# A change to a kernel

A Trainium2 kernel in Tile for eight cores. Each change is traced through the code before it is run; then its result is given, and at the end why.

## The inputs

From the reference program:

~~~python
D_MODEL = 1024
BATCH = 1
SEQ = 256
DEPTH = 2
MEM_LEN = 256
EPS = 1e-6
SB_HEADS = 8
SB_HEAD_DIM = 64
SB_WIDTH = SB_HEADS * SB_HEAD_DIM
SB_BLOCK = 128
GLA_HEADS = 4
GLA_DK = 64
GLA_DV = 128
GLA_KW = GLA_HEADS * GLA_DK
GLA_VW = GLA_HEADS * GLA_DV
GLA_GATE_RANK = 16
GLA_GATE_TAU = 16.0
GLA_CHUNK = 64
CA_HEADS = 4
CA_HEAD_DIM = 128
CA_WIDTH = CA_HEADS * CA_HEAD_DIM
N_BRANCH = 3
IN_SPLITS = (SB_WIDTH, SB_WIDTH, SB_WIDTH, GLA_KW, GLA_KW, GLA_VW, GLA_GATE_RANK, GLA_VW, CA_WIDTH, N_BRANCH * D_MODEL)
IN_WIDTH = 3 * SB_WIDTH + 2 * GLA_KW + 2 * GLA_VW + GLA_GATE_RANK + CA_WIDTH + N_BRANCH * D_MODEL
D_FF = 2816
N_EXPERTS = 8
TOP_K = 2
D_FF_EXPERT = 3584
N_DENSE = (DEPTH + 1) // 2
N_MOE = DEPTH // 2
kernel_name = 'hybrid_sb_gla_memxattn_moe_trunk'
_drawn_inputs = setup_float32
def setup_float32(seed: int = 0) -> dict:
    key = jax.random.key(0)
    ks = jax.random.split(key, 24)
    f32 = jnp.float32
    L = DEPTH
    def nrm(k, shape, fan_in):
        return jax.random.normal(k, shape, f32) * (fan_in ** -0.5)
    def gain(k, shape):
        return 1.0 + 0.1 * jax.random.normal(k, shape, f32)
    return {
        'x': jax.random.normal(ks[0], (BATCH, SEQ, D_MODEL), f32),
        'mem': jax.random.normal(ks[1], (BATCH, MEM_LEN, D_MODEL), f32),
        'mix_norm_g': gain(ks[2], (L, D_MODEL)),
        'w_in': nrm(ks[3], (L, D_MODEL, IN_WIDTH), D_MODEL),
        'sb_q_g': gain(ks[4], (L, SB_HEAD_DIM)),
        'sb_k_g': gain(ks[5], (L, SB_HEAD_DIM)),
        'gla_a_up': nrm(ks[6], (L, GLA_GATE_RANK, GLA_KW), GLA_GATE_RANK),
        'gla_a_b': 0.1 * jax.random.normal(ks[7], (L, GLA_KW), f32),
        'gla_o_g': gain(ks[8], (L, GLA_DV)),
        'ca_q_g': gain(ks[9], (L, CA_HEAD_DIM)),
        'ca_k_g': gain(ks[10], (L, CA_HEAD_DIM)),
        'mem_norm_g': gain(ks[11], (L, D_MODEL)),
        'w_mem_kv': nrm(ks[12], (L, D_MODEL, 2 * CA_WIDTH), D_MODEL),
        'w_br_sb': nrm(ks[13], (L, SB_WIDTH, D_MODEL), SB_WIDTH),
        'w_br_gla': nrm(ks[14], (L, GLA_VW, D_MODEL), GLA_VW),
        'w_br_ca': nrm(ks[15], (L, CA_WIDTH, D_MODEL), CA_WIDTH),
        'w_out': nrm(ks[16], (L, D_MODEL, D_MODEL), D_MODEL),
        'ffn_norm_g': gain(ks[17], (L, D_MODEL)),
        'ff_w_gate_up': nrm(ks[18], (N_DENSE, D_MODEL, 2 * D_FF), D_MODEL),
        'ff_w_down': nrm(ks[19], (N_DENSE, D_FF, D_MODEL), D_FF),
        'moe_w_router': nrm(ks[20], (N_MOE, D_MODEL, N_EXPERTS), D_MODEL),
        'moe_w_gate_up': nrm(ks[21], (N_MOE, N_EXPERTS, D_MODEL, 2 * D_FF_EXPERT), D_MODEL),
        'moe_w_down': nrm(ks[22], (N_MOE, N_EXPERTS, D_FF_EXPERT, D_MODEL), D_FF_EXPERT),
    }
def setup_float32(seed=0):
    import zlib
    import numpy as np
    out = dict(_drawn_inputs(seed))
    spreads = {}
    factors = {'ca_q_g': 2.844}
    for name, (base, spread) in spreads.items():
        noise = np.random.default_rng([zlib.crc32(name.encode()), seed]).standard_normal(out[name].shape)
        drawn = base * np.exp(spread * noise) if base else spread * noise
        out[name] = __import__('jax').numpy.asarray(drawn.astype(out[name].dtype))
    for name, factor in factors.items():
        out[name] = (out[name] * factor).astype(out[name].dtype)
    return out
def setup_inputs():
    return {k: jnp.asarray(v).astype(jnp.bfloat16) for k, v in setup_float32(0).items()}
~~~

## The kernel

This version passes the check below. Parts that the changes do not touch are left out, as marked.

~~~python
import ml_dtypes
import numpy as np
import concourse.bass as bass
import concourse.tile as tile
from concourse import mybir
F32 = mybir.dt.float32
BF = mybir.dt.bfloat16
ACT = mybir.ActivationFunctionType
OP = mybir.AluOpType
AX = mybir.AxisListType
ALL8 = ("core_a", "core_b", "hbm")
GROUPS = [list(range(8))]
EPS = 1e-6
CAP = 96
def input_shard_spec():
    return {
        "w_br_sb": (None, None, ALL8),
        "w_br_gla": (None, None, ALL8),
        "w_br_ca": (None, None, ALL8),
        "w_out": (None, ALL8, None),
        "ff_w_down": (None, ALL8, None),
        "moe_w_gate_up": (None, ALL8, None, None),
        "moe_w_down": (None, ALL8, None, None),
    }
CB = {}
# ... lines 26 to 41 left out
    for n, (name, _) in enumerate(parts):
        CB[name] = n * 128
    return np.concatenate([p for _, p in parts], axis=1).astype(ml_dtypes.bfloat16)
def _const_f():
    i = np.arange(128)
    t = np.arange(256)
    scan = np.broadcast_to((t % 64 != 0) * 1.0, (128, 256))
    iota = np.broadcast_to(t * 1.0, (128, 256))
    identf = (i[:, None] == i[None, :]) * 1.0
    sign = np.where(i < 64, 1 / 16.0, -1 / 16.0)[:, None]
    lay = [scan, iota, sign, np.zeros((128, 7)), identf]
    return np.concatenate(lay, axis=1).astype(np.float32)
def kernel(tc, ins, outs):
    nc = tc.nc
    out = outs[0]
    pid = nc.sync.partition_id()
# ... lines 58 to 61 left out
    def table(name):
        t = nc.scalar.preload_act_table_set(name)
        for i in tab[1]:
            tc.add_manual_dep(t.ins, i.ins.name, order, reason="function table order")
        tab[0], tab[1] = t, []
    def act(*a, **k):
        i = nc.scalar.activation(*a, **k)
        tc.add_manual_dep(i.ins, tab[0].ins.name, order, reason="function table order")
        tab[1].append(i)
        return i
# ... lines 72 to 74 left out
    cbd = nc.inline_tensor(_const_bf(), name="cbf")
    cfd = nc.inline_tensor(_const_f(), name="cff")
    sb = tc.sbuf_pool(name="sb", bufs=1)
    P = sb.__enter__()
    bigm = tc.sbuf_pool(name="big", bufs=1)
    BIG = bigm.__enter__()
    SLOT = 14336
    def slot(i, shape, dt, name, off=0):
        return BIG.tile(shape, dt, name=name, offset=i * SLOT + off)
    wcur = [0]
    woff = {}
    def T_at(shape, dt, key, name):
        n = int(np.prod(shape[1:])) * (4 if dt == F32 else 2)
        n = (n + 63) // 64 * 64
        if key not in woff:
            woff[key] = wcur[0]
            wcur[0] += n
            assert wcur[0] <= 2 * SLOT, wcur[0]
        return BIG.tile(shape, dt, name=name, offset=10 * SLOT + woff[key])
    psm = tc.psum_pool(name="ps", bufs=8)
    PS = psm.__enter__()
    def ps(shape, dtype=F32):
        return PS.tile(shape, dtype, tag="ps", name="psb")
    def ps512(n=512):
        return ps([128, n])
    xt = slot(4, [128, 2, 1024], BF, "xt")
    memt = slot(4, [128, 2, 1024], BF, "memt", 4096)
    for a in range(2):
        nc.scalar.dma_start(out=xt[:, a, :], in_=ins["x"][0, a * 128:a * 128 + 128, :])
    cb = P.tile([128, 1408], BF, name="cb")
    nc.scalar.dma_start(out=cb[:], in_=cbd[:, :])
    cf = P.tile([128, 648], F32, name="cf")
    nc.scalar.dma_start(out=cf[:], in_=cfd[:, :])
    def C(name, rows=128, base=0):
        return cb[base:base + rows, CB[name]:CB[name] + 128]
    scanm = cf[:, 0:256]
    iota = cf[:, 256:512]
    signc = cf[:, 512:513]
    identf = cf[:, 520:648]
    prow = P.tile([64, 128], BF, name="prow")
    nc.vector.memset(prow[:], 0.0)
    nc.gpsimd.dma_start(out=prow[0:16, :], in_=ins["mix_norm_g"][:, :].rearrange("l (k p) -> (l k) p", p=128))
    nc.gpsimd.dma_start(out=prow[16:32, :], in_=ins["mem_norm_g"][:, :].rearrange("l (k p) -> (l k) p", p=128))
    nc.gpsimd.dma_start(out=prow[32:48, :], in_=ins["ffn_norm_g"][:, :].rearrange("l (k p) -> (l k) p", p=128))
    nc.gpsimd.dma_start(out=prow[48:50, :], in_=ins["ca_q_g"][:, :])
    nc.gpsimd.dma_start(out=prow[50:52, :], in_=ins["ca_k_g"][:, :])
# ... lines 121 to 124 left out
    prow2 = P.tile([32, 128], BF, name="prow2")
# ... lines 126 to 129 left out
    aup = P.tile([16, 2, 128], BF, name="aup")
# ... lines 131 to 133 left out
    w_in = ins["w_in"]
    oth = h4 * 128 + (1 - pid % 2) * 64
    WM = 656
    def dma(eng, out, in_, after=None):
        d = eng.dma_start(out=out, in_=in_)
        if after is not None:
            tc.add_manual_dep(d.ins, after.ins.name, mybir.DependencyInfo(mybir.DependencyClass.Sync, mybir.DependencyReason.DATA),
                              reason="keeps bulk loads off the DMA queues until an exchange is out")
        return d
    def multi(l, c0, c1, n, off, w):
        return w_in[l, :, c0:c1].rearrange("(k p) (s c) -> p k s c", p=128, s=n)[:, :, :, bass.ds(off, w)]
    def view(t, n):
        return t.rearrange("p k (s c) -> p k s c", s=n)
    def kpc(ap):
        return ap.rearrange("(k p) c -> p k c", p=128)
    def load_win(l, ws, after=None):
        win = slot(ws, [128, 8, WM], BF, f"win{l}")
        for s in range(3):
            dma(nc.sync, win[:, :, s * 64:s * 64 + 64], kpc(w_in[l, :, bass.ds(s * 512 + pid * 64, 64)]), after)
        for s in range(2):
            dma(nc.sync, win[:, :, 320 + s * 64:384 + s * 64], kpc(w_in[l, :, bass.ds(1536 + s * 256 + h4 * 64, 64)]), after)
        dma(nc.sync, win[:, :, 576:640], kpc(w_in[l, :, bass.ds(2576 + pid * 64, 64)]), after)
        dma(nc.sync, win[:, :, 640:656], kpc(w_in[l, :, 2560:2576]), after)
        dma(nc.sync, win[:, :, 448:576], kpc(w_in[l, :, bass.ds(3088 + h4 * 128, 128)]), after)
        dma(nc.sync, win[:, :, 192:256], kpc(w_in[l, :, bass.ds(2048 + pid * 64, 64)]), after)
        dma(nc.sync, win[:, :, 256:320], kpc(w_in[l, :, bass.ds(2048 + oth, 64)]), after)
        return win
    class Blob:
        def __init__(self, l, cs):
            blob = slot(cs, [128, 7168], BF, f"blob{l}")
            self.l = l
            self.wmem = blob[:, 0:1536].rearrange("p (k c) -> p k c", k=8)
            self.wg = blob[:, 1536:4608].rearrange("p (b k c) -> p b k c", b=3, k=8)
            self.wbr = blob[:, 4608:6144].rearrange("p (g b c) -> p g b c", g=3, b=4)
            self.wo = blob[:, 6144:7168]
        def load_mem(self, after=None):
            dma(nc.sync, self.wmem[:, :, 0:128], kpc(ins["w_mem_kv"][self.l, :, bass.ds(h4 * 128, 128)]), after)
            dma(nc.sync, self.wmem[:, :, 128:192], kpc(ins["w_mem_kv"][self.l, :, bass.ds(512 + pid * 64, 64)]), after)
        def load_gates(self, after=None):
            for b in range(3):
                dma(nc.sync, self.wg[:, b], kpc(w_in[self.l, :, bass.ds(3600 + b * 1024 + pid * 128, 128)]), after)
        def load_out(self, after=None):
            for g, nm in enumerate(["w_br_sb", "w_br_gla", "w_br_ca"]):
                dma(nc.sync, self.wbr[:, g], ins[nm][self.l].rearrange("(q b) n -> q b n", b=4), after)
            dma(nc.sync, self.wo, ins["w_out"][self.l], after)
    UNITS = [2, 2, 3]
# ... lines 180 to 190 left out
    def piece_gu(u, part):
        base, off, n, j = gu[u]
        if u not in guw:
            guw[u] = slot(base, [128, 8, 2, n * 128], BF, f"gu{u}", off)
        return guw[u][:, :, part, :], kpc(ins["moe_w_gate_up"][0, 0, :, part * 3584 + j * 128:part * 3584 + (j + n) * 128])
    def piece_dn(k, a, b):
        if k not in dnw:
            dnw[k] = slot(8 + k, [128, 7, 1024], BF, f"dn{k}")
        return dnw[k][:, a:b, :], ins["moe_w_down"][0, 0, (k * 7 + a) * 128:(k * 7 + b) * 128, :].rearrange("(j p) d -> p j d", p=128)
# ... lines 200 to 202 left out
    for k in range(4):
        for a, b in [(0, 2), (2, 4), (4, 6), (6, 7)]:
            pieces.append((piece_dn, (k, a, b)))
    def moe_load(n, after=None):
        for _ in range(n):
            f, args = pieces.pop(0)
            o, i = f(*args)
            dma(nc.sync, o, i, after)
    win0 = load_win(0, 0)
    xo = slot(4, [32, 1024], BF, "xo", 12288)
    nc.sync.dma_start(out=xo[:], in_=ins["x"][0, bass.ds(pid * 32, 32), :])
    nc.sync.dma_start(out=memt[:], in_=ins["mem"][0].rearrange("(a p) d -> p a d", p=128))
    B0 = Blob(0, 1)
    B1 = Blob(1, 9)
    B0.load_mem()
# ... lines 218 to 220 left out
    ffd = slot(3, [128, 3, 1024], BF, "ffd")
    def load_ff(after):
        for hh in range(2):
            dma(nc.sync, ffgu[:, :, hh * 352:hh * 352 + 352], kpc(ins["ff_w_gate_up"][0, :, bass.ds(hh * 2816 + pid * 352, 352)]), after)
        dma(nc.sync, ffd[:, 0:2, :], ins["ff_w_down"][0, 0:256, :].rearrange("(j p) d -> p j d", p=128), after)
        dma(nc.sync, ffd[0:96, 2, :], ins["ff_w_down"][0, 256:352, :], after)
    moe_load(2)
    B1.load_mem()
    wr_b = P.tile([128, 8, 8], BF, name="wrb")
    nc.gpsimd.dma_start(out=wr_b[:], in_=ins["moe_w_router"][0].rearrange("(k p) e -> p k e", p=128))
    wr = P.tile([128, 8, 8], F32, name="wr")
    nc.vector.tensor_copy(wr[:], wr_b[:])
    pps = ps([128, 64], BF)
    nc.tensor.transpose(pps[:], prow[:], C("ident", 64)[:, 0:64])
    prm = P.tile([128, 64], F32, name="prm")
    nc.vector.tensor_copy(prm[:], pps[:])
    pps2 = ps([128, 32], BF)
    nc.tensor.transpose(pps2[:], prow2[:], C("ident", 32)[:, 0:32])
    prm2 = P.tile([128, 32], F32, name="prm2")
    nc.vector.tensor_copy(prm2[:], pps2[:])
    epsc = P.tile([128, 1], F32, name="epsc")
    nc.vector.memset(epsc[:], EPS)
    qg = P.tile([128, 8], F32, name="qg")
    nc.vector.memset(qg[:], 1.0)
    nc.vector.tensor_copy(qg[:, 0:2], prm[:, 52:54])
    nc.vector.tensor_scalar(qg[0:64, 0:2], prm[0:64, 52:54], 0.125, None, OP.mult)
    nc.vector.tensor_scalar(qg[:, 2:4], prm[:, 48:50], 128.0 ** -0.5, None, OP.mult)
    def rsqrt(o, i, scale=1.0):
        act(o, i, ACT.Ln, bias=epsc[0:o.shape[0], :], scale=scale)
        act(o, o, ACT.Exp, scale=-0.5)
    def rownorm_tm(src, nm):
        ss = P.tile([128, 2], F32, name=f"ss_{nm}")
        junk = slot(5, [128, 1024], BF, f"junk_{nm}", 8192)
        for a in range(2):
            act(junk[:], src[:, a, :], ACT.Square, accum_out=ss[:, a:a + 1])
        rs = P.tile([128, 2], F32, name=f"rs_{nm}")
        rsqrt(rs[:], ss[:], 1.0 / 1024)
        dst = slot(4, [128, 2, 1024], BF, f"n_{nm}", 8192)
        for a in range(2):
            nc.vector.tensor_scalar(dst[:, a, :], src[:, a, :], rs[:, a:a + 1], None, OP.mult)
        return dst
    def transpose_tm(src, dsts):
        for k2 in range(4):
            pt = ps([128, 2, 256], BF)
            for kk in range(2):
                for a in range(2):
                    k = k2 * 2 + kk
                    nc.tensor.transpose(pt[:, kk, a * 128:a * 128 + 128], src[:, a, k * 128:k * 128 + 128], C("ident"))
            for n, (d, g) in enumerate(dsts):
                for kk in range(2):
                    k = k2 * 2 + kk
                    if g is None:
                        nc.vector.tensor_copy(d[:, k, :], pt[:, kk, :])
                    elif (k + n) % 2 == 0:
                        nc.vector.tensor_scalar(d[:, k, :], pt[:, kk, :], g(k), None, OP.mult)
                    else:
                        act(d[:, k, :], pt[:, kk, :], ACT.Copy, scale=g(k))
    def exchange(dst, src, **kw):
        dst_ap = dst[:]
        src = src if isinstance(src, bass.AP) else src[:]
        with tc.collective(replica_groups=GROUPS, shared_outs=[dst_ap], sems=1) as cc:
            (r,) = cc.sems
            inc = cc.remote_dma_broadcast_einops(dst_ap, src, remote_sem=r, **kw)
            cc.wait_inc(r, inc, acquire=[dst_ap])
    xn = rownorm_tm(xt, "x")
    hT0 = P.tile([128, 8, 256], BF, name="hT0", tag="hT")
    transpose_tm(xn, [(hT0, lambda k: prm[:, k:k + 1])])
    memkv = {}
    def norm_cols(pt, ones, n, gain, dst, nm, parts=None):
        sq = P.tile([128, n], BF, name=f"sq_{nm}", tag="sq")
        act(sq[:], pt, ACT.Square)
        pv = ps([128, n])
        nc.tensor.matmul(pv[:], ones, sq[:], start=True, stop=True)
        rs = P.tile([128, n], F32, name=f"rsq_{nm}", tag="rsq")
        rsqrt(rs[:], pv[:])
        for o, a, b in dst:
            nc.vector.scalar_tensor_tensor(o, pt[a:b], gain[a:b], rs[a:b, :], OP.mult, OP.mult)
    xres = P.tile([128, 8, 32], F32, name="xres")
    mT = [slot(5, [128, 8, 256], BF, f"mT{l}", l * 4096) for l in range(2)]
    def mem_and_residual():
        px = ps([128, 8, 32], BF)
        for k in range(8):
            nc.tensor.transpose(px[:, k, :], xo[:, k * 128:k * 128 + 128], C("ident", 32)[:, 0:32])
        nc.vector.tensor_copy(xres[:], px[:])
        mn = rownorm_tm(memt, "m")
        transpose_tm(mn, [(mT[l], (lambda l: (lambda k: prm[:, 16 + l * 8 + k:17 + l * 8 + k]))(l)) for l in range(2)])
    def mem_kv(l):
        wmem = (B0, B1)[l].wmem
        pk = ps512(256)
        for k in range(8):
            nc.tensor.matmul(pk[:], wmem[:, k, 0:128], mT[l][:, k, :], start=k == 0, stop=k == 7)
        kc = P.tile([128, 256], BF, name=f"kc{l}")
        norm_cols(pk[:], C("o128"), 256, prm[:, 50 + l:51 + l], [(kc[:], 0, 128)], f"kc{l}")
        pv = ps([128, 2, 64])
        for a in range(2):
            for k in range(8):
                nc.tensor.matmul(pv[:, a, :], mT[l][:, k, a * 128:a * 128 + 128], wmem[:, k, 128:192], start=k == 0, stop=k == 7)
        mv = P.tile([128, 2, 64], BF, name=f"mv{l}")
        nc.vector.tensor_copy(mv[:], pv[:])
        memkv[l] = (kc, mv)
    def mixer(l, hT, win, B, hook_o, hook_y):
        wg, wbr, wo = B.wg, B.wbr, B.wo
        T = lambda shape, dt, nm: T_at(shape, dt, nm, f"{nm}_{l}")
        def proj(o, m):
            p = ps512(256)
            for k in range(8):
                nc.tensor.matmul(p[0:m, :], win[:, k, o:o + m], hT(k), start=k == 0, stop=k == 7)
            return p
        p_sb = proj(0, 128)
        p_ra = proj(576, 80)
        p_g = proj(320, 128)
        p_ca = proj(448, 128)
        vt = T([128, 2, 192], BF, "vt")
        p_v = ps([128, 2, 192])
        for a in range(2):
            for k in range(8):
                nc.tensor.matmul(p_v[:, a, :], hT(k, a), win[:, k, 128:320], start=k == 0, stop=k == 7)
        if l == 0:
            mem_and_residual()
            mem_kv(0)
        kc, mv = memkv[l]
        qT = T([64, 256], BF, "qT")
        kT = T([64, 256], BF, "kT")
        norm_cols(p_sb[:], C("bd64"), 256, qg[:, l:l + 1], [(qT[:], 0, 64), (kT[:], 64, 128)], f"sb{l}")
        nc.vector.tensor_copy(vt[:], p_v[:])
        z = ps([128, 384])
        nc.tensor.matmul(z[:, 0:256], kT[:, 0:128], qT[:, :], start=True, stop=False, skip_group_check=True)
        nc.tensor.matmul(z[:, 256:384], kT[:, 128:256], qT[:, 128:256], start=False, stop=False, skip_group_check=True)
        nc.tensor.matmul(z[:, 0:128], C("ident"), C("maskb"), start=False, stop=False, skip_group_check=True)
        nc.tensor.matmul(z[:, 256:384], C("ident"), C("maskb"), start=False, stop=True, skip_group_check=True)
        za = T([128, 384], F32, "za")
        act(za[:], z[:], ACT.Abs)
        act(za[:], za[:], ACT.Exp, scale=-1.0)
        act(za[:], za[:], ACT.Ln, bias=1.0)
        sp = T([128, 384], BF, "sp")
        nc.vector.scalar_tensor_tensor(sp[:], z[:], 0.0, za[:], OP.max, OP.add)
        nc.tensor.matmul(z[:, 0:256], C("nuincl"), sp[:, 0:256], start=False, stop=False, skip_group_check=True)
        nc.tensor.matmul(z[:, 128:256], C("nones"), sp[:, 256:384], start=False, stop=False, skip_group_check=True)
        nc.tensor.matmul(z[:, 256:384], C("nuincl"), sp[:, 256:384], start=False, stop=True, skip_group_check=True)
        wT = T([128, 384], BF, "wT")
        act(wT[:], z[:], ACT.Exp)
        po = ps512(256)
        nc.tensor.matmul(po[0:64, :], vt[:, 0, 0:64], wT[:, 0:256], start=True, stop=False, skip_group_check=True)
        nc.tensor.matmul(po[0:64, 128:256], vt[:, 1, 0:64], wT[:, 256:384], start=False, stop=True, skip_group_check=True)
        osend = T([64, 3, 256], BF, "osend")
        nc.vector.tensor_copy(osend[:, 0, :], po[0:64, :])
        gaT = T([16, 256], BF, "gaT")
        nc.vector.tensor_copy(gaT[:], p_ra[64:80, :])
        p_la = ps512(256)
        nc.tensor.matmul(p_la[:], aup[:, l, :], gaT[:], start=True, stop=True)
        ab = prm2[:, l:l + 1]
        t1 = T([128, 256], F32, "t1")
        act(t1[:], p_la[:], ACT.Abs, bias=ab)
        act(t1[:], t1[:], ACT.Exp, scale=-1.0)
        act(t1[:], t1[:], ACT.Ln, bias=1.0)
        t2 = T([128, 256], F32, "t2")
        nc.vector.tensor_scalar(t2[:], p_la[:], ab, 0.0, OP.add, OP.min)
        nc.vector.tensor_tensor(t2[:], t2[:], t1[:], OP.subtract)
        cum = T([128, 256], F32, "cum")
        nc.vector.tensor_tensor_scan(cum[:], scanm, t2[:], 0.0, OP.mult, OP.add)
        Ex = T([128, 256], F32, "Ex")
        act(Ex[:], cum[:], ACT.Exp, scale=signc)
        qd = T([64, 256], BF, "qd")
        ki = T([64, 256], BF, "ki")
        nc.vector.scalar_tensor_tensor(qd[:], p_g[0:64, :], 0.125, Ex[0:64, :], OP.mult, OP.mult)
        nc.vector.tensor_tensor(ki[:], p_g[64:128, :], Ex[64:128, :], OP.mult)
        p_kt = ps([128, 2, 64], BF)
        for a in range(2):
            nc.tensor.transpose(p_kt[:, a, :], ki[:, a * 128:a * 128 + 128], C("ident", 64)[:, 0:64])
        kit = T([128, 2, 64], BF, "kit")
        act(kit[:], p_kt[:], ACT.Copy)
        p_s = ps([128, 2, 128])
        for a in range(2):
            nc.tensor.matmul(p_s[:, a, :], ki[:, a * 128:a * 128 + 128], qd[:, a * 128:a * 128 + 128], start=True, stop=True)
        scT = T([128, 2, 128], BF, "scT")
        for a in range(2):
            nc.vector.tensor_tensor(scT[:, a, :], p_s[:, a, :], C("glam"), OP.mult)
        p_kvs = [ps([64, 2, 128]), ps([64, 1, 128])]
        for n in range(3):
            a, b = n // 2, (n % 2) * 64
            nc.tensor.matmul(p_kvs[n % 2][:, n // 2, :], kit[b:b + 64, a, :], vt[b:b + 64, a, 64:192], start=True, stop=True)
        kvd = T([64, 3, 128], F32, "kvd")
        st = T([64, 3, 128], BF, "st")
        for n in range(3):
            act(kvd[:, n, :], p_kvs[n % 2][:, n // 2, :], ACT.Copy, scale=Ex[0:64, 64 * n + 63:64 * n + 64])
        for n in range(1, 3):
            nc.vector.scalar_tensor_tensor(kvd[:, n, :], kvd[:, n - 1, :], Ex[0:64, 64 * n + 63:64 * n + 64], kvd[:, n, :], OP.mult, OP.add)
        nc.vector.tensor_copy(st[:], kvd[:])
        p_o = ps512(256)
        for a in range(2):
            nc.tensor.matmul(p_o[:, a * 128:a * 128 + 128], vt[:, a, 64:192], scT[:, a, :], start=a == 0, stop=False, skip_group_check=True)
        for n in range(1, 4):
            nc.tensor.matmul(p_o[:, n * 64:n * 64 + 64], st[:, n - 1, :], qd[:, n * 64:n * 64 + 64], start=False, stop=n == 3, skip_group_check=True)
        gsq = T([128, 256], BF, "gsq")
        act(gsq[:], p_o[:], ACT.Square)
        p_gs = ps512(256)
        nc.tensor.matmul(p_gs[:], C("o128"), gsq[:], start=True, stop=True)
        grs = T([64, 256], F32, "grs")
        act(grs[:], p_gs[0:64, :], ACT.Ln, bias=epsc[0:64, :])
        er = T([64, 256], F32, "er")
        act(er[:], p_ra[0:64, :], ACT.Exp, scale=-1.0)
        act(er[:], er[:], ACT.Ln, bias=1.0)
        nc.vector.scalar_tensor_tensor(er[:], grs[:], 0.5, er[:], OP.mult, OP.add)
        sr = T([64, 256], F32, "sr")
        act(sr[:], er[:], ACT.Exp, scale=-1.0)
        nc.vector.scalar_tensor_tensor(sr[:], p_ra[0:64, :], prm2[0:64, 2 + l:3 + l], sr[:], OP.mult, OP.mult)
        nc.vector.tensor_tensor(osend[:, 1, :], p_o[0:64, :], sr[:], OP.mult)
        qc = T([128, 256], BF, "qc")
        norm_cols(p_ca[:], C("o128"), 256, qg[:, 2 + l:3 + l], [(qc[:], 0, 128)], f"ca{l}")
        p_sc = ps([128, 2, 256])
        for a in range(2):
            nc.tensor.matmul(p_sc[:, a, :], qc[:, a * 128:a * 128 + 128], kc[:], start=True, stop=True)
        mx = T([128, 2], F32, "mx")
        nc.vector.tensor_reduce(mx[:], p_sc[:], AX.X, OP.max, negate=True)
        pe = T([128, 2, 256], BF, "pe")
        sm = T([128, 2], F32, "sm")
        for a in range(2):
            act(pe[:, a, :], p_sc[:, a, :], ACT.Exp, bias=mx[:, a:a + 1], accum_out=sm[:, a:a + 1])
        nc.vector.reciprocal(sm[:], sm[:])
        for a in range(2):
            nc.vector.tensor_scalar(pe[:, a, :], pe[:, a, :], sm[:, a:a + 1], None, OP.mult)
        p_pt = ps([128, 2, 256], BF)
        for m in range(2):
            for a in range(2):
                nc.tensor.transpose(p_pt[:, m, a * 128:a * 128 + 128], pe[:, a, m * 128:m * 128 + 128], C("ident"))
        pT = T([128, 2, 256], BF, "pT")
        nc.vector.tensor_copy(pT[:], p_pt[:])
        p_oc = ps512(256)
        for m in range(2):
            nc.tensor.matmul(p_oc[0:64, :], mv[:, m, :], pT[:, m, :], start=m == 0, stop=m == 1)
        anc = act(osend[:, 2, :], p_oc[0:64, :], ACT.Copy)
        orecv = P.tile([128, 4, 3, 256], BF, name=f"orecv{l}", tag="hd")
        exchange(orecv, osend, repeat="R (a b) g t -> S (R a) b g t", sizes={"b": 4})
        hook_o(anc)
        sg = T([128, 3, 256], F32, "sg")
        for b in range(3):
            p = ps512(256)
            for k in range(8):
                nc.tensor.matmul(p[:], wg[:, b, k, :], hT(k), start=k == 0, stop=k == 7)
            act(sg[:, b, :], p[:], ACT.Exp, scale=-1.0)
        act(sg[:], sg[:], ACT.Ln, bias=1.0)
        act(sg[:], sg[:], ACT.Exp, scale=-1.0)
        mrg = T([128, 256], F32, "mrg")
        mrgb = T([128, 256], BF, "mrgb")
        tmp = T([128, 256], F32, "tmpm")
        for i, g in enumerate([1, 2, 0]):
            p = ps512(256)
            for b in range(4):
                nc.tensor.matmul(p[:], wbr[:, g, b, :], orecv[:, b, g, :], start=b == 0, stop=b == 3)
            if i == 0:
                nc.vector.tensor_tensor(mrg[:], sg[:, g, :], p[:], OP.mult)
            else:
                nc.vector.tensor_tensor(tmp[:], sg[:, g, :], p[:], OP.mult)
                nc.vector.tensor_tensor(mrgb[:] if i == 2 else mrg[:], mrg[:], tmp[:], OP.add)
        ysend = P.tile([128, 8, 8, 32], BF, name=f"ys_m{l}", tag="ysend")
        for m2 in range(4):
            p = ps([128, 2, 256])
            for mm in range(2):
                m = m2 * 2 + mm
                nc.tensor.matmul(p[:, mm, :], wo[:, m * 128:m * 128 + 128], mrgb[:], start=True, stop=True)
            anc = evac_y(ysend, p, m2)
        yrecv = P.tile([128, 8, 256], BF, name=f"yr_m{l}", tag="yrecv")
        exchange_y(yrecv, ysend)
        hook_y(anc)
        return yrecv
    def evac_y(ysend, p, m2):
        dst = ysend[:, :, 2 * m2:2 * m2 + 2, :].rearrange("p s m t -> p m s t")
        src = p[:].rearrange("p m (s t) -> p m s t", s=8)
        if m2 % 2 == 0:
            for mm in range(2):
                nc.vector.tensor_copy(dst[:, mm], src[:, mm])
        else:
            for mm in range(2):
                i = act(dst[:, mm], src[:, mm], ACT.Copy)
            return i
    def exchange_y(yrecv, ysend):
        with tc.collective(replica_groups=GROUPS, shared_outs=[yrecv[:]], sems=1) as cc:
            (r,) = cc.sems
            inc = cc.remote_dma_broadcast_einops(yrecv[:], ysend[:].rearrange("p s m t -> p s (m t)"), remote_sem=r,
                                                 rearrange="R p S f -> S p R f")
            cc.wait_inc(r, inc, acquire=[yrecv[:]])
    last = [None]
    def add_and_norm(yrecv, gcol, nm, want_f32=False):
        p = ps512(256)
        for r in range(8):
            nc.tensor.matmul(p[:], C("ident"), yrecv[:, r, :], start=r == 0, stop=r == 7)
        nc.vector.tensor_tensor(xres[:], xres[:], p[:].rearrange("p (k t) -> p k t", k=8), OP.add)
        sq = P.tile([128, 8, 32], BF, name=f"hsq_{nm}", tag="hsq")
        act(sq[:], xres[:], ACT.Square)
        xg = P.tile([128, 8, 32], F32, name=f"xg_{nm}", tag="xg")
        nc.vector.tensor_tensor(xg[:], xres[:], prm[:, gcol:gcol + 8].unsqueeze(2).to_broadcast([128, 8, 32]), OP.mult)
        pm = ps([128, 32])
        for k in range(8):
            nc.tensor.matmul(pm[:], C("o1024"), sq[:, k, :], start=k == 0, stop=k == 7)
        rs = P.tile([128, 32], F32, name=f"hrs_{nm}", tag="hrs")
        rsqrt(rs[:], pm[:])
        h = P.tile([128, 8, 32], BF, name=f"h_{nm}", tag="hloc")
        rsb = rs[:].unsqueeze(1).to_broadcast([128, 8, 32])
        if want_f32:
            nc.vector.tensor_tensor(xg[:], xg[:], rsb, OP.mult)
            act(h[:], xg[:], ACT.Copy)
            return h, xg
        last[0] = nc.vector.tensor_tensor(h[:], xg[:], rsb, OP.mult)
        return h
    def gather_h(h, nm, contig=False):
        hr = P.tile([128, 8, 256], BF, name=f"hr_{nm}", tag="hT")
        exchange(hr, h[:].rearrange("p k t -> p (k t)"), repeat="R p f -> S p R f")
        v = hr[:].rearrange("p r (k t) -> p r k t", k=8)
        if contig:
            hc = P.tile([128, 8, 256], BF, name=f"hc_{nm}", tag="ysend")
            for a in range(2):
                for q in range(4):
                    r = a * 4 + q
                    nc.gpsimd.tensor_copy(hc[:, :, r * 32:r * 32 + 32], v[:, r])
        def f(k, a=None):
            return v[:, :, k, :] if a is None else hc[:, k, a * 128:a * 128 + 128]
        return f
    def hT0f(k, a=None):
        return hT0[:, k, :] if a is None else hT0[:, k, a * 128:a * 128 + 128]
    def silu_mul(dst, pg, pu, n, w, nm):
        e = P.tile([128, 288], F32, name=f"e_{nm}", tag="silu_e", bufs=2)
        act(e[0:n, 0:w], pg, ACT.Silu)
        nc.vector.tensor_tensor(dst, e[0:n, 0:w], pu, OP.mult)
# ... lines 544 to 546 left out
    hT = gather_h(h2, "f0")
# ... lines 548 to 558 left out
    ys = P.tile([128, 8, 8, 32], BF, name="ys_f0", tag="ysend")
    for m2 in range(4):
        p = ps([128, 2, 256])
        for mm in range(2):
            m = m2 * 2 + mm
            for j in range(3):
                n = 128 if j < 2 else 96
                nc.tensor.matmul(p[:, mm, :], ffd[0:n, j, m * 128:m * 128 + 128], hid[0:n, j, :], start=j == 0, stop=j == 2)
        anc = evac_y(ys, p, m2)
    table("natural_log_exp_and_others")
    yr = P.tile([128, 8, 256], BF, name="yr_f0", tag="yrecv")
    exchange_y(yr, ys)
    B1.load_gates(anc)
    mem_kv(1)
    h1 = add_and_norm(yr, 8, "m1")
    hT = gather_h(h1, "m1", True)
    B1.load_out(last[0])
    moe_load(7, last[0])
    yr = mixer(1, hT, win1, B1, lambda a: moe_load(4, a), lambda a: moe_load(3, a))
    h2, h2f = add_and_norm(yr, 40, "f1", want_f32=True)
    plg = ps([32, 8])
    for k in range(8):
        nc.tensor.matmul(plg[:], h2f[:, k, :], wr[:, k, :], start=k == 0, stop=k == 7)
    lg = P.tile([32, 8], F32, name="lg")
    nc.vector.tensor_copy(lg[:], plg[:])
    top = P.tile([32, 8], F32, name="top")
    nc.vector.max(top[:], lg[:])
    nm1 = P.tile([32, 1], F32, name="nm1")
    nc.vector.tensor_scalar(nm1[:], top[:, 0:1], -1.0, None, OP.mult)
    el = P.tile([32, 8], F32, name="el")
    act(el[:], lg[:], ACT.Exp, bias=nm1[:])
    es = P.tile([32, 1], F32, name="es")
    em = P.tile([32, 8], F32, name="em")
    nc.vector.scalar_tensor_tensor(em[:], lg[:], top[:, 1:2], el[:], OP.is_ge, OP.mult, accum_out=es[:])
    nc.vector.reciprocal(es[:], es[:])
    hs = P.tile([32, 1032], BF, name="hs", tag="hs")
# ... lines 595 to 598 left out
            nc.tensor.transpose(pt[:, kk, :], h2[:, hf * 4 + kk, :], C("ident"))
# ... lines 600 to 604 left out
    hg = P.tile([128, 2, 1032], BF, name="hgr", tag="yrecv")
    exchange(hg, hs, repeat="R (a b) f -> S (R a) b f", sizes={"b": 2})
    moe_load(len(pieces), anc)
    cmb = P.tile([128, 2], F32, name="cmb")
    nc.vector.tensor_copy(cmb[:], hg[:, :, bass.ds(1024 + pidv, 1)].rearrange("p a b -> p (a b)"))
    mk = P.tile([128, 2], F32, name="mk")
    nc.vector.tensor_scalar(mk[:], cmb[:], 0.0, None, OP.is_gt)
    mkb = P.tile([128, 2], BF, name="mkb")
# ... lines 613 to 616 left out
    pos = P.tile([128, 2], F32, name="pos")
    nc.vector.tensor_copy(pos[:], pp[:])
    def moe_block(base, cap, nm):
        pm = P.tile([128, 2, cap], BF, name=f"pm_{nm}", tag="pm")
        pw = P.tile([128, 2, cap], BF, name=f"pw_{nm}", tag="pw")
# ... lines 622 to 624 left out
        hgT = P.tile([128, 8, cap], BF, name=f"hgT_{nm}", tag="hgT")
# ... lines 626 to 637 left out
            nc.tensor.transpose(pwp[:, b, :], pw[:, b, :], C("ident"))
        pwT = P.tile([cap, 2, 128], BF, name=f"pwT_{nm}", tag="pwT")
        nc.vector.tensor_copy(pwT[:], pwp[:])
        hd = P.tile([128, 28, cap], BF, name=f"hd_{nm}", tag="hd")
        for u in range(12):
            base, off, n, j = gu[u]
            pg = ps([128, n, cap])
            pu = ps([128, n, cap])
            for part, dst in enumerate((pg, pu)):
                for jj in range(n):
                    for k in range(8):
                        nc.tensor.matmul(dst[:, jj, :], guw[u][:, k, part, jj * 128:jj * 128 + 128], hgT[:, k, :], start=k == 0, stop=k == 7)
            silu_mul(hd[:, j:j + n, :].rearrange("p a b -> p (a b)"), pg[:].rearrange("p a b -> p (a b)"),
                     pu[:].rearrange("p a b -> p (a b)"), 128, n * cap, f"{nm}{u}")
        y = P.tile([cap, 1024], BF, name=f"y_{nm}", tag="hs")
        py = [ps([cap, 512]) for _ in range(2)]
        for j in range(28):
            for hf in range(2):
                nc.tensor.matmul(py[hf][:], hd[:, j, :], dnw[j // 7][:, j % 7, hf * 512:hf * 512 + 512], start=j == 0, stop=j == 27)
        nc.vector.tensor_copy(y[:, 0:512], py[0][:])
        act(y[:, 512:1024], py[1][:], ACT.Copy)
        res = []
        for hf in range(2):
            for b in range(2):
                p = ps512()
                nc.tensor.matmul(p[:], pwT[:, b, :], y[:, hf * 512:hf * 512 + 512], start=True, stop=True)
                res.append((hf, b, p))
        return res
    yt = P.tile([128, 2, 1024], BF, name="yt", tag="ysend")
    for hf, b, p in moe_block(0, CAP, "a"):
# ... lines 668 to 671 left out
    yr = P.tile([128, 2, 1024], BF, name="ytr", tag="yrecv")
    exchange(yr, yt, rearrange="R (S p) b f -> S (R p) b f")
    oo = P.tile([32, 1024], BF, name="oo", tag="hs")
    pfin = [ps([32, 512]) for _ in range(2)]
    for hf in range(2):
        for kk in range(4):
            nc.tensor.matmul(pfin[hf][:, kk * 128:kk * 128 + 128], xres[:, hf * 4 + kk, :], identf, start=kk == 0, stop=False, skip_group_check=True)
    for hf in range(2):
        p = pfin[hf]
        for b in range(2):
            nc.tensor.matmul(p[:], cb[:, CB["sel"] + 32 * b:CB["sel"] + 32 * b + 32], yr[:, b, hf * 512:hf * 512 + 512], start=False, stop=b == 1, skip_group_check=True)
        if hf == 0:
            nc.vector.tensor_copy(oo[:, 0:512], p[:])
        else:
            act(oo[:, 512:1024], p[:], ACT.Copy)
    of = P.tile([128, 2, 1024], BF, name="of", tag="hT")
    exchange(of, oo, repeat="R (a b) f -> S (R a) b f", sizes={"b": 2})
# ... lines 689 to 694 left out
~~~

## The check

Each version is built for the chip and then run in the instruction-level simulator with its race detector on. The run must end, and the outputs must be finite and agree with the reference within bounds. A version can fail by a data race, a semaphore race, a deadlock, NaN or inf, wrong values, a read of memory that it has not written, or a refusal by the build. The simulator fills memory that was never written with NaN and refuses most reads of bytes that still belong to an earlier tile. Tile gives a tile its slot at its first write; tiles of one tag take their slots in the order in which the code first writes them, while other ready work may be reordered; a deadlock over slots is found when the kernel is built.

## Change 1, to the kernel above

~~~diff
--- before.py
+++ after.py
@@ -91,20 +91,31 @@
             wcur[0] += n
             assert wcur[0] <= 2 * SLOT, wcur[0]
         return BIG.tile(shape, dt, name=name, offset=10 * SLOT + woff[key])
-    psm = tc.psum_pool(name="ps", bufs=8)
+    psm = tc.psum_pool(name="ps", bufs=1)
     PS = psm.__enter__()
-    def ps(shape, dtype=F32):
-        return PS.tile(shape, dtype, tag="ps", name="psb")
+    def ps(shape, dtype=F32, tag="ps"):
+        if tag == "ps":
+            return PS.tile(shape, dtype, tag="ps", name="psb", bufs=4)
+        return PS.tile(shape, dtype, tag=tag, name=tag, bufs=1)
     def ps512(n=512):
         return ps([128, n])
+    def sync_after(i, anchor):
+        tc.add_manual_dep(i.ins, anchor.ins.name, mybir.DependencyInfo(mybir.DependencyClass.Sync, mybir.DependencyReason.DATA),
+                          reason="placed behind its anchor")
+    def warm(n, anchor):
+        junk = ps([128, 512], tag="pz")
+        for _ in range(n):
+            m = nc.tensor.matmul(junk[:], cb[:, 0:128], cb[:, 0:512], start=True, stop=True)
+            sync_after(m, anchor)
     xt = slot(4, [128, 2, 1024], BF, "xt")
     memt = slot(4, [128, 2, 1024], BF, "memt", 4096)
+    cb = P.tile([128, 1408], BF, name="cb")
+    cf = P.tile([128, 648], F32, name="cf")
     for a in range(2):
         nc.scalar.dma_start(out=xt[:, a, :], in_=ins["x"][0, a * 128:a * 128 + 128, :])
-    cb = P.tile([128, 1408], BF, name="cb")
-    nc.scalar.dma_start(out=cb[:], in_=cbd[:, :])
-    cf = P.tile([128, 648], F32, name="cf")
-    nc.scalar.dma_start(out=cf[:], in_=cfd[:, :])
+    nc.scalar.dma_start(out=cb[:, 0:128], in_=cbd[:, 0:128])
+    nc.scalar.dma_start(out=memt[:], in_=ins["mem"][0].rearrange("(a p) d -> p a d", p=128))
+    nc.scalar.dma_start(out=cb[:, 128:1408], in_=cbd[:, 128:1408])
     def C(name, rows=128, base=0):
         return cb[base:base + rows, CB[name]:CB[name] + 128]
     scanm = cf[:, 0:256]
@@ -148,13 +159,14 @@
         return ap.rearrange("(k p) c -> p k c", p=128)
     def load_win(l, ws, after=None):
         win = slot(ws, [128, 8, WM], BF, f"win{l}")
-        for s in range(3):
+        dma(nc.sync, win[:, :, 640:656], kpc(w_in[l, :, 2560:2576]), after)
+        dma(nc.sync, win[:, :, 576:640], kpc(w_in[l, :, bass.ds(2576 + pid * 64, 64)]), after)
+        for s in range(2):
             dma(nc.sync, win[:, :, s * 64:s * 64 + 64], kpc(w_in[l, :, bass.ds(s * 512 + pid * 64, 64)]), after)
         for s in range(2):
             dma(nc.sync, win[:, :, 320 + s * 64:384 + s * 64], kpc(w_in[l, :, bass.ds(1536 + s * 256 + h4 * 64, 64)]), after)
-        dma(nc.sync, win[:, :, 576:640], kpc(w_in[l, :, bass.ds(2576 + pid * 64, 64)]), after)
-        dma(nc.sync, win[:, :, 640:656], kpc(w_in[l, :, 2560:2576]), after)
         dma(nc.sync, win[:, :, 448:576], kpc(w_in[l, :, bass.ds(3088 + h4 * 128, 128)]), after)
+        dma(nc.sync, win[:, :, 128:192], kpc(w_in[l, :, bass.ds(1024 + pid * 64, 64)]), after)
         dma(nc.sync, win[:, :, 192:256], kpc(w_in[l, :, bass.ds(2048 + pid * 64, 64)]), after)
         dma(nc.sync, win[:, :, 256:320], kpc(w_in[l, :, bass.ds(2048 + oth, 64)]), after)
         return win
@@ -211,7 +223,7 @@
     win0 = load_win(0, 0)
     xo = slot(4, [32, 1024], BF, "xo", 12288)
     nc.sync.dma_start(out=xo[:], in_=ins["x"][0, bass.ds(pid * 32, 32), :])
-    nc.sync.dma_start(out=memt[:], in_=ins["mem"][0].rearrange("(a p) d -> p a d", p=128))
+    nc.sync.dma_start(out=cf[:], in_=cfd[:, :])
     B0 = Blob(0, 1)
     B1 = Blob(1, 9)
     B0.load_mem()
@@ -234,10 +246,6 @@
     nc.tensor.transpose(pps[:], prow[:], C("ident", 64)[:, 0:64])
     prm = P.tile([128, 64], F32, name="prm")
     nc.vector.tensor_copy(prm[:], pps[:])
-    pps2 = ps([128, 32], BF)
-    nc.tensor.transpose(pps2[:], prow2[:], C("ident", 32)[:, 0:32])
-    prm2 = P.tile([128, 32], F32, name="prm2")
-    nc.vector.tensor_copy(prm2[:], pps2[:])
     epsc = P.tile([128, 1], F32, name="epsc")
     nc.vector.memset(epsc[:], EPS)
     qg = P.tile([128, 8], F32, name="qg")
@@ -297,13 +305,22 @@
             nc.vector.scalar_tensor_tensor(o, pt[a:b], gain[a:b], rs[a:b, :], OP.mult, OP.mult)
     xres = P.tile([128, 8, 32], F32, name="xres")
     mT = [slot(5, [128, 8, 256], BF, f"mT{l}", l * 4096) for l in range(2)]
-    def mem_and_residual():
+    def residual():
         px = ps([128, 8, 32], BF)
         for k in range(8):
             nc.tensor.transpose(px[:, k, :], xo[:, k * 128:k * 128 + 128], C("ident", 32)[:, 0:32])
         nc.vector.tensor_copy(xres[:], px[:])
+    def mem_hT():
         mn = rownorm_tm(memt, "m")
         transpose_tm(mn, [(mT[l], (lambda l: (lambda k: prm[:, 16 + l * 8 + k:17 + l * 8 + k]))(l)) for l in range(2)])
+    def params2():
+        pps2 = ps([128, 32], BF)
+        nc.tensor.transpose(pps2[:], prow2[:], C("ident", 32)[:, 0:32])
+        prm2 = P.tile([128, 32], F32, name="prm2")
+        nc.vector.tensor_copy(prm2[:], pps2[:])
+        return prm2
+    mem_hT()
+    prm2 = params2()
     def mem_kv(l):
         wmem = (B0, B1)[l].wmem
         pk = ps512(256)
@@ -321,29 +338,50 @@
     def mixer(l, hT, win, B, hook_o, hook_y):
         wg, wbr, wo = B.wg, B.wbr, B.wo
         T = lambda shape, dt, nm: T_at(shape, dt, nm, f"{nm}_{l}")
-        def proj(o, m):
-            p = ps512(256)
+        pA = ps([128, 2, 256], tag="pa")
+        pB = ps([128, 2, 256], tag="pb")
+        def proj(dst, o, m):
             for k in range(8):
-                nc.tensor.matmul(p[0:m, :], win[:, k, o:o + m], hT(k), start=k == 0, stop=k == 7)
-            return p
-        p_sb = proj(0, 128)
-        p_ra = proj(576, 80)
-        p_g = proj(320, 128)
-        p_ca = proj(448, 128)
+                nc.tensor.matmul(dst, win[:, k, o:o + m], hT(k), start=k == 0, stop=k == 7, skip_group_check=True)
+        proj(pA[0:80, 0, :], 576, 80)
+        proj(pB[:, 0, :], 0, 128)
+        proj(pA[:, 1, :], 320, 128)
+        proj(pB[:, 1, :], 448, 128)
         vt = T([128, 2, 192], BF, "vt")
-        p_v = ps([128, 2, 192])
+        p_v = ps([128, 2, 192], tag="pc")
         for a in range(2):
             for k in range(8):
                 nc.tensor.matmul(p_v[:, a, :], hT(k, a), win[:, k, 128:320], start=k == 0, stop=k == 7)
+        osend = T([64, 3, 256], BF, "osend")
         if l == 0:
-            mem_and_residual()
+            residual()
             mem_kv(0)
         kc, mv = memkv[l]
+        gaT = T([16, 256], BF, "gaT")
+        nc.vector.tensor_copy(gaT[:], pA[64:80, 0, :])
+        p_la = ps512(256)
+        nc.tensor.matmul(p_la[:], aup[:, l, :], gaT[:], start=True, stop=True)
+        ab = prm2[:, l:l + 1]
+        t1 = T([128, 256], F32, "t1")
+        act(t1[:], p_la[:], ACT.Abs, bias=ab)
+        act(t1[:], t1[:], ACT.Exp, scale=-1.0)
+        act(t1[:], t1[:], ACT.Ln, bias=1.0)
+        t2 = T([128, 256], F32, "t2")
+        nc.vector.tensor_scalar(t2[:], p_la[:], ab, 0.0, OP.add, OP.min)
+        nc.vector.tensor_tensor(t2[:], t2[:], t1[:], OP.subtract)
+        cum = T([128, 256], F32, "cum")
+        nc.vector.tensor_tensor_scan(cum[:], scanm, t2[:], 0.0, OP.mult, OP.add)
+        Ex = T([128, 256], F32, "Ex")
+        act(Ex[:], cum[:], ACT.Exp, scale=signc)
+        qd = T([64, 256], BF, "qd")
+        ki = T([64, 256], BF, "ki")
+        nc.vector.scalar_tensor_tensor(qd[:], pA[0:64, 1, :], 0.125, Ex[0:64, :], OP.mult, OP.mult)
+        nc.vector.tensor_tensor(ki[:], pA[64:128, 1, :], Ex[64:128, :], OP.mult)
+        nc.vector.tensor_copy(vt[:], p_v[:])
         qT = T([64, 256], BF, "qT")
         kT = T([64, 256], BF, "kT")
-        norm_cols(p_sb[:], C("bd64"), 256, qg[:, l:l + 1], [(qT[:], 0, 64), (kT[:], 64, 128)], f"sb{l}")
-        nc.vector.tensor_copy(vt[:], p_v[:])
-        z = ps([128, 384])
+        norm_cols(pB[:, 0, :], C("bd64"), 256, qg[:, l:l + 1], [(qT[:], 0, 64), (kT[:], 64, 128)], f"sb{l}")
+        z = ps([128, 384], tag="pz")
         nc.tensor.matmul(z[:, 0:256], kT[:, 0:128], qT[:, :], start=True, stop=False, skip_group_check=True)
         nc.tensor.matmul(z[:, 256:384], kT[:, 128:256], qT[:, 128:256], start=False, stop=False, skip_group_check=True)
         nc.tensor.matmul(z[:, 0:128], C("ident"), C("maskb"), start=False, stop=False, skip_group_check=True)
@@ -362,28 +400,7 @@
         po = ps512(256)
         nc.tensor.matmul(po[0:64, :], vt[:, 0, 0:64], wT[:, 0:256], start=True, stop=False, skip_group_check=True)
         nc.tensor.matmul(po[0:64, 128:256], vt[:, 1, 0:64], wT[:, 256:384], start=False, stop=True, skip_group_check=True)
-        osend = T([64, 3, 256], BF, "osend")
         nc.vector.tensor_copy(osend[:, 0, :], po[0:64, :])
-        gaT = T([16, 256], BF, "gaT")
-        nc.vector.tensor_copy(gaT[:], p_ra[64:80, :])
-        p_la = ps512(256)
-        nc.tensor.matmul(p_la[:], aup[:, l, :], gaT[:], start=True, stop=True)
-        ab = prm2[:, l:l + 1]
-        t1 = T([128, 256], F32, "t1")
-        act(t1[:], p_la[:], ACT.Abs, bias=ab)
-        act(t1[:], t1[:], ACT.Exp, scale=-1.0)
-        act(t1[:], t1[:], ACT.Ln, bias=1.0)
-        t2 = T([128, 256], F32, "t2")
-        nc.vector.tensor_scalar(t2[:], p_la[:], ab, 0.0, OP.add, OP.min)
-        nc.vector.tensor_tensor(t2[:], t2[:], t1[:], OP.subtract)
-        cum = T([128, 256], F32, "cum")
-        nc.vector.tensor_tensor_scan(cum[:], scanm, t2[:], 0.0, OP.mult, OP.add)
-        Ex = T([128, 256], F32, "Ex")
-        act(Ex[:], cum[:], ACT.Exp, scale=signc)
-        qd = T([64, 256], BF, "qd")
-        ki = T([64, 256], BF, "ki")
-        nc.vector.scalar_tensor_tensor(qd[:], p_g[0:64, :], 0.125, Ex[0:64, :], OP.mult, OP.mult)
-        nc.vector.tensor_tensor(ki[:], p_g[64:128, :], Ex[64:128, :], OP.mult)
         p_kt = ps([128, 2, 64], BF)
         for a in range(2):
             nc.tensor.transpose(p_kt[:, a, :], ki[:, a * 128:a * 128 + 128], C("ident", 64)[:, 0:64])
@@ -406,7 +423,7 @@
         for n in range(1, 3):
             nc.vector.scalar_tensor_tensor(kvd[:, n, :], kvd[:, n - 1, :], Ex[0:64, 64 * n + 63:64 * n + 64], kvd[:, n, :], OP.mult, OP.add)
         nc.vector.tensor_copy(st[:], kvd[:])
-        p_o = ps512(256)
+        p_o = ps([128, 256], tag="pc")
         for a in range(2):
             nc.tensor.matmul(p_o[:, a * 128:a * 128 + 128], vt[:, a, 64:192], scT[:, a, :], start=a == 0, stop=False, skip_group_check=True)
         for n in range(1, 4):
@@ -418,15 +435,15 @@
         grs = T([64, 256], F32, "grs")
         act(grs[:], p_gs[0:64, :], ACT.Ln, bias=epsc[0:64, :])
         er = T([64, 256], F32, "er")
-        act(er[:], p_ra[0:64, :], ACT.Exp, scale=-1.0)
+        act(er[:], pA[0:64, 0, :], ACT.Exp, scale=-1.0)
         act(er[:], er[:], ACT.Ln, bias=1.0)
         nc.vector.scalar_tensor_tensor(er[:], grs[:], 0.5, er[:], OP.mult, OP.add)
         sr = T([64, 256], F32, "sr")
         act(sr[:], er[:], ACT.Exp, scale=-1.0)
-        nc.vector.scalar_tensor_tensor(sr[:], p_ra[0:64, :], prm2[0:64, 2 + l:3 + l], sr[:], OP.mult, OP.mult)
+        nc.vector.scalar_tensor_tensor(sr[:], pA[0:64, 0, :], prm2[0:64, 2 + l:3 + l], sr[:], OP.mult, OP.mult)
         nc.vector.tensor_tensor(osend[:, 1, :], p_o[0:64, :], sr[:], OP.mult)
         qc = T([128, 256], BF, "qc")
-        norm_cols(p_ca[:], C("o128"), 256, qg[:, 2 + l:3 + l], [(qc[:], 0, 128)], f"ca{l}")
+        norm_cols(pB[:, 1, :], C("o128"), 256, qg[:, 2 + l:3 + l], [(qc[:], 0, 128)], f"ca{l}")
         p_sc = ps([128, 2, 256])
         for a in range(2):
             nc.tensor.matmul(p_sc[:, a, :], qc[:, a * 128:a * 128 + 128], kc[:], start=True, stop=True)
@@ -449,9 +466,6 @@
         for m in range(2):
             nc.tensor.matmul(p_oc[0:64, :], mv[:, m, :], pT[:, m, :], start=m == 0, stop=m == 1)
         anc = act(osend[:, 2, :], p_oc[0:64, :], ACT.Copy)
-        orecv = P.tile([128, 4, 3, 256], BF, name=f"orecv{l}", tag="hd")
-        exchange(orecv, osend, repeat="R (a b) g t -> S (R a) b g t", sizes={"b": 4})
-        hook_o(anc)
         sg = T([128, 3, 256], F32, "sg")
         for b in range(3):
             p = ps512(256)
@@ -460,6 +474,10 @@
             act(sg[:, b, :], p[:], ACT.Exp, scale=-1.0)
         act(sg[:], sg[:], ACT.Ln, bias=1.0)
         act(sg[:], sg[:], ACT.Exp, scale=-1.0)
+        orecv = P.tile([128, 4, 3, 256], BF, name=f"orecv{l}", tag="hd")
+        exchange(orecv, osend, repeat="R (a b) g t -> S (R a) b g t", sizes={"b": 4})
+        hook_o(anc)
+        warm(7, anc)
         mrg = T([128, 256], F32, "mrg")
         mrgb = T([128, 256], BF, "mrgb")
         tmp = T([128, 256], F32, "tmpm")
@@ -482,6 +500,7 @@
         yrecv = P.tile([128, 8, 256], BF, name=f"yr_m{l}", tag="yrecv")
         exchange_y(yrecv, ysend)
         hook_y(anc)
+        warm(6, anc)
         return yrecv
     def evac_y(ysend, p, m2):
         dst = ysend[:, :, 2 * m2:2 * m2 + 2, :].rearrange("p s m t -> p m s t")
@@ -513,7 +532,9 @@
         for k in range(8):
             nc.tensor.matmul(pm[:], C("o1024"), sq[:, k, :], start=k == 0, stop=k == 7)
         rs = P.tile([128, 32], F32, name=f"hrs_{nm}", tag="hrs")
-        rsqrt(rs[:], pm[:])
+        act(rs[:], pm[:], ACT.Ln, bias=epsc[:])
+        lr = act(rs[:], rs[:], ACT.Exp, scale=-0.5)
+        warm(10, lr)
         h = P.tile([128, 8, 32], BF, name=f"h_{nm}", tag="hloc")
         rsb = rs[:].unsqueeze(1).to_broadcast([128, 8, 32])
         if want_f32:
@@ -569,6 +590,7 @@
     yr = P.tile([128, 8, 256], BF, name="yr_f0", tag="yrecv")
     exchange_y(yr, ys)
     B1.load_gates(anc)
+    warm(4, anc)
     mem_kv(1)
     h1 = add_and_norm(yr, 8, "m1")
     hT = gather_h(h1, "m1", True)
@@ -650,7 +672,7 @@
             silu_mul(hd[:, j:j + n, :].rearrange("p a b -> p (a b)"), pg[:].rearrange("p a b -> p (a b)"),
                      pu[:].rearrange("p a b -> p (a b)"), 128, n * cap, f"{nm}{u}")
         y = P.tile([cap, 1024], BF, name=f"y_{nm}", tag="hs")
-        py = [ps([cap, 512]) for _ in range(2)]
+        py = [ps([cap, 512], tag="pa"), ps([cap, 512], tag="pb")]
         for j in range(28):
             for hf in range(2):
                 nc.tensor.matmul(py[hf][:], hd[:, j, :], dnw[j // 7][:, j % 7, hf * 512:hf * 512 + 512], start=j == 0, stop=j == 27)
@@ -672,7 +694,7 @@
     yr = P.tile([128, 2, 1024], BF, name="ytr", tag="yrecv")
     exchange(yr, yt, rearrange="R (S p) b f -> S (R p) b f")
     oo = P.tile([32, 1024], BF, name="oo", tag="hs")
-    pfin = [ps([32, 512]) for _ in range(2)]
+    pfin = [ps([32, 512], tag="pc"), ps([32, 512], tag="pz")]
     for hf in range(2):
         for kk in range(4):
             nc.tensor.matmul(pfin[hf][:, kk * 128:kk * 128 + 128], xres[:, hf * 4 + kk, :], identf, start=kk == 0, stop=False, skip_group_check=True)
~~~

### Trace

1. Hunks in order.
   - PSUM pool: `bufs=1`, tag `ps` with 4 buffers, tags `pa`, `pb`, `pc`, `pz` with one each. `sync_after` and `warm` are new.
   - Constants: `cb`'s load is split at column 128. `memt` moves to the scalar queue and `cf` to sync.
   - `load_win`: new order of loads.
   - `pps2`/`prm2` move into `params2`. `mem_and_residual` splits into `residual` and `mem_hT`.
   - Mixer: `pA`, `pB` each hold two projections; `p_v` and `p_o` are in `pc`, `z` in `pz`. The gate chain moves ahead of the `sb` chain, and `sg` ahead of the exchange.
   - `warm` calls of 7, 6, 10 and 4.
   - `py` is in `pa`/`pb`, `pfin` in `pc`/`pz`.

2. Does PSUM fit? 4 + 1 + 1 + 1 + 1 = 8 banks of 2 KiB. The largest special tiles are `[128, 2, 256]` fp32 = 2048 bytes and `[cap, 512]` = 2048 bytes, one bank each. The space is exactly the eight banks.

3. Are all columns of `win` still loaded? Now 640:656, 576:640, 0:64 and 64:128 (s = 0, 1), 320:384 and 384:448, 448:576, 128:192 from `1024 + pid * 64`, 192:256, 256:320. The old s = 2 source was `2 * 512 + pid * 64`, the same address. The union is 0:656.

4. Constants. `cb[:, 0:128]` and `cb[:, 128:1408]` cover 1408 columns. `cf` is loaded whole before its first traced reader, the scan. `memt` has its load traced before `mem_hT()`. `warm` closes over `cb`, which is assigned before any call of it. `_const_bf` is partly left out, but the `C` names index the same columns as before.

5. Does early `mem_hT()` overwrite live bytes? `n_m` sits at slot 4 + 8192, the same bytes as `n_x`; `transpose_tm(xn, ...)` is traced before it, so overlap tracking makes the write wait for those transposes. `memt` is 4096..8192 and `xo` 12288..14336, both disjoint from `n_m`. `mT` takes slot 5 at 0..8192 and `junk_m` begins at 8192. Its gains come from `prm` and its bias from `epsc`, both written earlier. `prm2` is returned before `mixer` reads `prm2[:, l:l + 1]`. That hunk is in order.

6. Do two groups in `pA` destroy each other? Trip k = 0 of `proj(pA[0:80, 0, :], 576, 80)` has `start=True`, k = 7 ends it. Then `proj(pA[:, 1, :], ...)` starts in the same bank and clears bits in all four quadrants. The Trainium skill's PSUM page states that `first_mm` clears bits and not data, so the finished half keeps its values, provided the groups do not interleave. Accesses of one bank by PE keep queue order under Tile, and the first group is traced whole before the second. `pB` is the same with M = 128. `pA[80:128, 0, :]` is never written; the readers take `pA[64:80, 0, :]`, `pA[0:64, 0, :]` and both halves of `pA[:, 1, :]`. No unwritten read.

7. Can a reader of `pA` collide with PE in that bank? `gaT`'s copy is traced after the `pA[:, 1, :]` matmuls, and same-bank pairs of two engines are serialised by Tile. ACT's `er` reading and DVE's `sr` reading of `pA[0:64, 0, :]` are in a dependency chain through `er`. Nothing unordered remains.

8. Stale bits in shared banks. `z` follows `warm` junk in layer 1, whose bits are set over 512 columns. `z[:, 0:256]` has `start=True` with 128 output partitions, so bits of the whole bank clear; `z[:, 256:384]` with `start=False` then overwrites, and the later additions accumulate. `p_o` in `pc`: a = 0 starts and clears, a = 1 overwrites its columns, n = 1..3 add. `pfin` in `pc`/`pz` starts at kk = 0 over quadrant 0 and names 32 partitions. `py` starts at j = 0. All right.

9. Can slots deadlock? Order on `pz`: `z` (layer 0), junk 7, junk 6, junks of `add_and_norm` and of the f0 stage, `z` (layer 1), more junk, then `pfin[1]`. `z` is released after `act(wT[:], z[:], ACT.Exp)`, which needs no later `pz` tile. Junk has only writers, each waiting on an anchor traced earlier: `anc` (the `osend` copy or `evac_y`'s m2 = 3, which returns `i`) or `lr`. Order on `pc`: `p_v`, freed by the `vt` copy; `p_o`, freed by `osend[:, 1, :]`; `pfin[0]` last. The `vt` copy now sits behind `ki`, which needs `Ex`, `p_la` and `pA`, none of them needing `pc`.

10. Are four `ps` slots enough? Walk the mixer: `px`, `pk`, `norm_cols`' `pv`, `pv`, `p_la`, `pv`, `po`, `p_kt`, `p_s`, two `p_kvs`, `p_gs`, `pv`, `p_sc`, `p_pt`, `p_oc`, three `sg` tiles, three `mrg` tiles, four `wo` tiles. `pk` stays live across one later tile; `p_s` plus two `p_kvs` is three; `p_sc` is read before `p_pt` is needed. Each consumer depends on at most a few tiles before it. In `moe_block`, `pg` and `pu` make two per trip of u, so two trips fit. In code order `res` is the tightest: (0,0), (0,1), (1,0), (1,1), four `ps512()` tiles, traced before the caller's loop that consumes them. Predecessors `pg`/`pu` release through `silu_mul`, so four fit exactly. The loop body and the dense-FF and gather lines are left out; what they hold cannot be read.

11. Moved reads in the mixer. `osend` is made earlier; `T_at` only assigns offsets per key, and the same keys give the same sum, so the 2-slot assertion is unchanged. Layer 1 finds each key at its layer 0 offset. `gaT` through `ki` use `aup`, `prm2`, `scanm`, `signc`, all written before. `sq` and `rsq` tags still go `kc0`, `sb0`, `ca0`.

12. `sg` before the exchange: it reads `wg` and `hT`, not `orecv`. Could the order leave a peer waiting? `sg` depends on nothing remote beyond `hT`, so every core reaches its send. `hook_o(anc)` is traced later with the same anchor.

13. New operands. `warm` multiplies bf16 `cb[:, 0:128]` by `cb[:, 0:512]` into 512 fp32 columns, the bank limit, legal for TensorE. `act(rs[:], pm[:], ACT.Ln, bias=epsc[:])` with no scale equals the old call with scale 1.0 on 128 partitions. `norm_cols(pB[:, 0, :], ...)` takes an AP, sliced `pt[a:b]` as before; its DVE op has one PSUM tensor and `rs` in SBUF. `sync_after` passes arguments in the same order as `dma`: the later instruction, then its anchor's name.

14. Weighing: no fault was found. The riskiest new access is the second start in `pA`'s bank over a finished half, closed by the program order of the `proj` calls together with bits-only clearing. The tightest count in code order is `res` against four slots, closed by `py` moving to `pa`/`pb`. The residual risk is in left-out users of `ps`. The forecast is that it passes.

Verdict before the run: it passes the check (chance of passing: 84 in 100).

### Result

The version passed the check.

## Why change 1 passed

A near version was refused by the build:

~~~text
ValueError: Not enough space for pool "ps" with 18 kb per partition, max_allocated=0 in MemoryType.PSUM. There was 8 banks left
Pool allocated at kernel.py:118
~~~

From that version to this one:

~~~diff
--- before.py
+++ after.py
@@ -104,5 +104,5 @@
                           reason="placed behind its anchor")
     def warm(n, anchor):
-        junk = ps([128, 512], tag="pj")
+        junk = ps([128, 512], tag="pz")
         for _ in range(n):
             m = nc.tensor.matmul(junk[:], cb[:, 0:128], cb[:, 0:512], start=True, stop=True)
~~~

The easiest place to break is the PSUM budget, because the change turns one tag of eight buffers into several tags. The pool is opened with `bufs=1`, but the helper sets the counts: `bufs=4` for tag `ps`, and `bufs=1` for every other tag. The tags in this version are `ps`, `pa`, `pb`, `pc` and `pz`, so 4 + 1 + 1 + 1 + 1 = 8 buffers. Tile pads each to one bank; the PSUM skill page gives 8 banks of 2 KiB per partition. Nothing is spare.

The line that keeps it right is `junk = ps([128, 512], tag="pz")`: the warm-up tile shares the buffer of `z` and of `pfin[1]`. The near version writes `tag="pj"`, a ninth buffer. Nine times 2 KiB is the message's "18 kb per partition", against "8 banks left". The one differing line accounts for the refusal.

Sharing is harmless because `z` is finished with at `act(wT[:], z[:], ACT.Exp)`, each junk tile waits only on data, an anchor and a `pz` tile that are all traced before it, and the next `z` opens with `start=True` over 128 partitions. Its bank's written-bits are therefore cleared, and the junk data are overwritten rather than added to.

On a chip. No chip run of this version is shown, and a pass in the simulator leaves that open.

The trace in hindsight. The forecast was right. Step 2 decided it: 4 + 1 + 1 + 1 + 1 = 8 banks, which the near version's message confirms by failing at nine. Step 9 gives the release order on `pz` that makes the sharing safe, and step 8 the clearing by `start=True`.

One claim is false. Step 14 says the `res` count is "closed by `py` moving to `pa`/`pb`". The copies into `y` release `py` without needing any later `ps` tile, so the four `res` tiles would have found slots either way; step 10's count of four against four closes it.

Step 10 partly rested on left-out lines of `moe_block` and its caller's loop. The pass settles slot deadlock in this build.

To carry over. When one PSUM tag is split into several, add up the buffers of every tag, each at least one bank, against the 8 banks, and check that any tag with one buffer shared by scratch and real tiles releases each tile without needing a later one.
